# Grouped-query softmax attention with exponentials split over ScalarE and VectorE

A Trainium2 kernel in Tile, and a series of changes to it. Each change is traced through the code, then its result is given.

A Python planner, `Plan`, models the engines' timings and emits a list of events, which `kernel_body` sorts by time and turns into instructions for 64 jobs, one per batch and query head. TensorE computes a chunk's scores into one of three PSUM slots. ScalarE then exponentiates them with `AF.Exp`, or VectorE does so by bit manipulation and a quadratic. The `pv` matmuls multiply the exponentials with `va`, whose extra column of ones yields the softmax sums, into two alternating PSUM banks in groups of seven pieces. `rec` and `norm` then divide into `ost`, and `store` writes each job to `out`. The framework adds the semaphores for data dependencies; the planner's slot and bank bookkeeping decides the order in which instructions are written.

## The reference

~~~python
import numpy as np
def setup_inputs():
    batch, n_q_heads, n_kv_heads, seq, head_dim = (8, 8, 2, 1024, 64)
    return {'q': np.random.randn(batch, n_q_heads, seq, head_dim).astype(np.float32) * 0.1, 'k': np.random.randn(batch, n_kv_heads, seq, head_dim).astype(np.float32) * 0.1, 'v': np.random.randn(batch, n_kv_heads, seq, head_dim).astype(np.float32) * 0.1}
def reference(q: np.ndarray, k: np.ndarray, v: np.ndarray) -> np.ndarray:
    n_q_heads = q.shape[1]
    n_kv_heads = k.shape[1]
    heads_per_group = n_q_heads // n_kv_heads
    head_dim = q.shape[-1]
    scale = 1.0 / np.sqrt(head_dim)
    output = np.zeros_like(q)
    for g in range(n_kv_heads):
        q_start = g * heads_per_group
        q_end = q_start + heads_per_group
        q_group = q[:, q_start:q_end, :, :].copy()
        k_group = k[:, g:g + 1, :, :].copy()
        v_group = v[:, g:g + 1, :, :].copy()
        scores = scale * np.matmul(q_group, k_group.transpose(0, 1, 3, 2))
        scores_max = np.max(scores, axis=-1, keepdims=True)
        attn = np.exp(scores - scores_max)
        attn = attn / (np.sum(attn, axis=-1, keepdims=True) + 1e-08)
        output[:, q_start:q_end, :, :] = np.matmul(attn, v_group)
    return output.astype(np.float32)
import numpy as _np_drawn
_drawn = setup_inputs
def setup_inputs():
    _np_drawn.random.seed(158817809)
    return _drawn()
~~~

## The kernel

This version passes the check below.

~~~python
import math
from contextlib import ExitStack
import concourse.bass as bass
import concourse.tile as tile
from concourse import bass_utils, mybir
from concourse._compat import with_exitstack
from concourse.masks import make_identity
M_START = 5250
M_KREST = 650
M_SWAP = 1600
M_Q1 = 3400
M_QSTEP = 2700
M_WARM = 6400
M_FILL = 40000
M_IDLE = 350
M_DUMMY = 110
M_SEE = 51
M_PAIR = 226
M_PTAIL = 205
M_SWITCH = 93
M_MM = 31.2
M_PVTAIL = 180
M_ACT = 917
M_ATAIL = 107
M_FIX = 66
M_DTAIL = 80
M_DEP = 34
M_D1 = 1.042
M_D2 = 0.521
M_D4 = 0.261
M_REC = 90
M_GP = 850
M_GLATE = 2000
M_GAP = 120
M_RUNWAY = 2200
M_BACK = 3000
M_WAIT = 150
M_TOL = 0
HORIZON = 9000
W_A = 1.0
W_D = .28
W_P = 0
W_LAG = 0
INF = float("inf")
PB = 7
NPIECE = 8
GRAIN = 2
MXD = 2
MORE = 32
TAIL = 2
GC = 0
GQ = 2
STEPS = (("zh", M_D4), ("two", M_D4), ("mul", M_D2), ("add", M_D2))
class Chain:
    def __init__(self, id, nsteps):
        self.id, self.nsteps = id, nsteps
        self.pairs = []
        self.at = 0
        self.parts = 1
        self.cols = 1024
        self.end = 0
    def copy(self):
        c = Chain.__new__(Chain)
        c.__dict__.update(self.__dict__)
        c.pairs = self.pairs[:]
        return c
    def left(self):
        n = len(self.pairs)
        return sum(
            M_FIX + (self.cols if k == "mul" else 1024) * n * r
            for k, r in STEPS[self.at : self.nsteps]
        )
class State:
    LISTS = "nxt dcount pcnt pmax a_of mms slot aq dq out norms lastp".split()
    def copy(self):
        c = State.__new__(State)
        c.__dict__.update(self.__dict__)
        for k in self.LISTS:
            setattr(c, k, getattr(self, k)[:])
        new = {}
        def twin(ch):
            if ch is None:
                return None
            if ch.id not in new:
                new[ch.id] = ch.copy()
            return new[ch.id]
        c.chains = [twin(x) for x in self.chains]
        c.open = twin(self.open)
        c.gq = [(t, twin(x), i) for t, x, i in self.gq]
        c.heads = {k: v[:] for k, v in self.heads.items()}
        c.ev = None
        return c
    def note(self, *e):
        if self.ev is not None:
            self.ev.append(e)
class Plan:
    def __init__(self, nj, npt, nct, nyt):
        self.nj, self.npt, self.nct, self.nyt = nj, npt, nct, nyt
        self.last = (nj - 1) * NPIECE
        self.groups = [(i, min(i + PB, self.last)) for i in range(0, self.last, PB)]
        self.groups += [(self.last, self.last + NPIECE)]
        self.group_of = [g for g, (lo, hi) in enumerate(self.groups) for _ in range(lo, hi)]
        self.qready = [M_START] + [M_START + M_Q1 + M_QSTEP * j for j in range(nj - 1)]
        s = State()
        s.nxt = [0] * nj
        s.dcount = [0] * nj
        s.pcnt = [0] * nj
        s.pmax = [0] * nj
        s.a_of = [0] * nj
        s.mms = [8] * nj
        s.slot = [M_START, M_START + M_KREST, M_START + M_SWAP - 600]
        s.aq, s.dq = [], []
        s.out = [M_START, M_START]
        s.norms, s.gq = [], []
        s.tP = s.tA = M_START
        s.tD = M_START + M_SWAP
        s.tG = M_START + 9000
        s.endA, s.endD = s.tA, s.tD
        s.idleA = s.idleD = s.waste = 0
        s.mode = s.open = s.dlast = None
        s.dend = 0
        s.chains, s.heads, s.nch = [], {}, 0
        s.pc = s.done = s.a = s.used_p = s.used_c = 0
        s.lastp, s.left, s.spare = [INF] * 8, 8, None
        s.placed = 0
        s.end = False
        s.ev = []
        self.run(s)
    def ready(self, s, j, c, t):
        s.pcnt[j] += 1
        s.pmax[j] = max(s.pmax[j], t)
        if j == self.nj - 1:
            s.lastp[c] = t
    def part(self, s, ch, end):
        ch.parts -= 1
        ch.end = max(ch.end, end)
        if not ch.parts:
            for j, c in ch.pairs:
                self.ready(s, j, c, ch.end)
    def act(self, s):
        t = s.tA
        if not s.aq:
            s.tA = max(t, s.tP) + 1
        elif s.aq[0][0] > t:
            s.tA = s.aq[0][0]
        else:
            _, sl, j, c = s.aq.pop(0)
            s.note(t, "act", sl, j, c)
            s.idleA += t - s.endA
            s.tA = s.endA = t + M_ACT
            s.slot[sl] = s.tA + M_ATAIL + M_SEE
            self.ready(s, j, c, s.slot[sl])
    def gpsimd(self, s, t, j):
        g = s.placed + 1
        if 4 * g - 1 <= j < self.nj and 4 * g < self.nj:
            s.placed = g
            s.note(t, "gplace", None, g, None)
            s.tG = t + M_GP
        elif s.gq and s.gq[0][0] <= t and s.tG <= t:
            _, ch, i = s.gq.pop(0)
            s.note(t, "gmul", None, ch.id, i)
            s.tG = t + M_GP
            self.part(s, ch, s.tG + M_SEE + M_GLATE)
    def dve(self, s):
        t, nj, end = s.tD, self.nj, None
        if s.dq and s.dq[0][0] <= t:
            _, sl, j, c = s.dq.pop(0)
            n = len(STEPS) if j >= nj - TAIL else 3
            if s.open and s.open.nsteps != n:
                s.chains.append(s.open)
                s.open = None
            if s.open is None:
                s.open = Chain(s.nch, n)
                s.heads[s.nch] = []
                s.nch += 1
                s.used_c += 1
            ch = s.open
            ch.pairs.append((j, c))
            if j not in s.heads[ch.id]:
                s.heads[ch.id].append(j)
            self.gpsimd(s, t, j)
            s.note(t, "dpass", sl, (ch.id, len(ch.pairs) - 1), (j, c))
            end = t + M_FIX + 1024 * M_D1
            s.slot[sl] = end + M_DTAIL + M_SEE
            s.dlast = (ch.id, 0)
            if len(ch.pairs) == 2:
                s.chains.append(ch)
                s.open = None
        elif s.norms and s.norms[0][0] <= t and s.norms[0][1] == "rec":
            _, _, lo, hi = s.norms[0]
            s.note(t, "rec", (lo, hi), None, None)
            end = t + M_REC
            s.dlast = lo
            s.norms[0] = (end, "norm", lo, hi)
        else:
            best = None
            if s.norms and s.norms[0][0] <= t:
                late = s.dlast == s.norms[0][2]
                best = (late, 5 if late else 0, None)
            for ch in s.chains:
                late = s.dlast == (ch.id, ch.at) and ch.at in (0, 3)
                key = (late, 3 - ch.at, ch)
                if best is None or key[:2] < best[:2]:
                    best = key
            if best:
                at = max(t, s.dend + M_DEP) if best[0] else t
                ch = best[2]
                if ch is None:
                    _, _, lo, hi = s.norms.pop(0)
                    s.note(t, "norm", (lo, hi), None, None)
                    end = at + M_FIX + 64 * (hi - lo) * M_D1
                    s.out[self.group_of[lo] % 2] = end + M_DTAIL + M_SEE
                    s.dlast = None
                    s.end = s.pc == self.last and not s.left and not s.norms
                else:
                    n = len(ch.pairs)
                    kind, rate = STEPS[ch.at]
                    if kind == "zh" and GC and ch.pairs[0][0] < nj - TAIL - 3 and len(s.gq) < GQ:
                        end = at + M_FIX + 1024 * n * rate
                        s.gq += [(end + M_DTAIL + M_SEE, ch, i) for i in range(n)]
                        ch.parts += n
                        ch.cols -= GC
                    cols = ch.cols if kind == "mul" else 1024
                    s.note(t, kind, None, ch.id, n, cols)
                    end = at + M_FIX + cols * n * rate
                    ch.at += 1
                    s.dlast = (ch.id, ch.at)
                    if ch.at == ch.nsteps:
                        s.chains.remove(ch)
                        self.part(s, ch, end + M_DTAIL + M_SEE)
        if end:
            s.idleD += t - s.endD
            s.tD = s.endD = end
            s.dend = end + M_DTAIL
        else:
            s.tD = max(t, s.tP) + 1
            for q in (s.dq, s.norms):
                if q:
                    s.tD = min(s.tD, q[0][0])
    def pick_d(self, s):
        for j in range(s.a, min(self.nj, s.a + 3)):
            if s.nxt[j] < 8 and s.dcount[j] < MXD + (j % MORE == MORE // 2) and self.qready[j] <= s.tP:
                return j
        return None
    def choices(self, s):
        t, nj = s.tP, self.nj
        while s.a < nj and s.nxt[s.a] == 8:
            s.a += 1
        a = s.a
        cold = 2 if t < M_WARM else 1
        free = [x for x in (0, 1, 2) if s.slot[x] <= t]
        runway = s.tA - t + M_ACT * len(s.aq)
        slack = runway - cold * M_PAIR - M_PTAIL - (M_SWITCH if s.mode != "s" else 0)
        can_a = a < nj and len(s.aq) < 2 and self.qready[a] <= t and s.used_p < self.npt
        dj = None
        held = len({ch.id for ch in s.chains} | {x[1].id for x in s.gq})
        if not s.dq and held < self.nyt and (s.open or s.used_c < self.nct):
            if max(s.tD - t, 0) + sum(ch.left() for ch in s.chains) < M_BACK:
                dj = self.pick_d(s)
        s.free, s.dj = free, dj
        can = []
        kind = None
        if free:
            can += ["A"] * can_a + ["D"] * (dj is not None)
            if dj is not None:
                if not can_a:
                    kind = "D"
                elif len(free) > 1 or slack <= M_GAP or s.mode == "s":
                    other = min(s.slot[x] for x in (0, 1, 2) if x != free[0])
                    late = not s.aq and other > s.tA - M_PAIR - M_PTAIL + M_TOL
                    kind = "A" if late or slack <= M_PAIR else "D"
            elif can_a:
                full = len(free) > 1 or s.mode == "s"
                if slack <= M_GAP or (full and runway < M_RUNWAY):
                    kind = "A"
        pv = s.pc < self.last and (
            s.done > 0
            or (
                s.pcnt[s.pc // NPIECE] == 8
                and s.pmax[s.pc // NPIECE] <= t
                and s.out[self.group_of[s.pc] % 2] <= t
            )
        )
        wait = s.mode == "s" and any(t < x <= t + M_WAIT for x in s.slot)
        can += ["V"] * pv + ["W"] * (wait and (can_a or dj is not None))
        if kind is None:
            if wait and (dj is not None or (can_a and runway < M_RUNWAY + M_WAIT)):
                kind = "W"
            elif pv:
                kind = "V"
            elif s.left and a == nj and (free or s.spare is not None) and min(s.lastp) <= t:
                kind = "L"
            elif t < M_FILL and all(x <= t or x > t + M_IDLE for x in s.slot + [self.other(s, t)]):
                kind = "F"
            else:
                kind = "W"
        return kind, [x for x in can if x != kind]
    def other(self, s, t):
        return 0 if s.out[1 - self.group_of[s.pc] % 2] <= t else t + 1
    def turn(self, s, mode):
        if s.mode != mode:
            s.tP += M_SWITCH
            s.waste += M_SWITCH
            s.mode = mode
    def pe(self, s, kind):
        t, nj = s.tP, self.nj
        if kind in "AD":
            self.turn(s, "s")
            sl = s.free[0]
            j = s.a if kind == "A" else s.dj
            c = s.nxt[j]
            s.nxt[j] += 1
            s.note(s.tP, "score", sl, j, c)
            s.tP += M_PAIR * (2 if t < M_WARM else 1)
            s.slot[sl] = INF
            (s.aq if kind == "A" else s.dq).append((s.tP + M_PTAIL, sl, j, c))
            if kind == "A":
                s.a_of[j] += 1
                s.used_p += 1
            else:
                s.dcount[j] += 1
                if j < nj - TAIL:
                    s.mms[j] += 1
        elif kind == "V":
            self.turn(s, "v")
            total = s.mms[s.pc // NPIECE]
            n = min(GRAIN, total - s.done)
            if total - s.done - n < 2:
                n = total - s.done
            s.note(s.tP, "pv", s.pc, s.done, n)
            s.tP += n * M_MM
            s.done += n
            if s.done == total:
                s.done = 0
                s.pc += 1
                lo, hi = self.groups[self.group_of[s.pc - 1]]
                if s.pc == hi:
                    s.out[self.group_of[lo] % 2] = INF
                    s.norms.append((s.tP + M_PVTAIL, "rec", lo, hi))
                if s.pc % NPIECE == 0:
                    j = s.pc // NPIECE - 1
                    s.used_p -= s.a_of[j]
                    for ch in list(s.heads):
                        if j in s.heads[ch]:
                            s.heads[ch].remove(j)
                        if not s.heads[ch] and not (s.open and s.open.id == ch):
                            del s.heads[ch]
                            s.used_c -= 1
        elif kind == "L":
            if s.spare is None:
                s.spare = s.free[0]
                s.slot[s.spare] = INF
            self.turn(s, "v")
            c = min(range(8), key=lambda c: s.lastp[c])
            s.lastp[c] = INF
            s.left -= 1
            s.note(s.tP, "pvl", c, s.left, None)
            s.tP += NPIECE * M_MM
            if not s.left:
                s.norms.append((s.tP + M_PVTAIL, "rec", self.last, self.last + NPIECE))
        elif kind == "F":
            s.note(s.tP, "dummy", 1 - self.group_of[s.pc] % 2, None, None)
            s.tP += M_DUMMY
            s.mode = "v"
        else:
            x = min([x for x in s.slot if x > t] + [max(s.tA, t) + 1, max(s.tD, t) + 1, t + 60])
            s.tP = max(x, t + 5)
            s.waste += s.tP - t
        if s.open and not s.dq and s.a >= nj - 2 and self.pick_d(s) is None:
            s.chains.append(s.open)
            s.open = None
    def step(self, s):
        t = min(s.tP, s.tA, s.tD)
        if t > 1e6:
            raise RuntimeError("the plan does not end")
        if s.tA == t:
            self.act(s)
        elif s.tD == t:
            self.dve(s)
        else:
            return t
        return None
    def cost(self, s, kind, until):
        self.pe(s, kind)
        while min(s.tP, s.tA, s.tD) < until and not s.end:
            if self.step(s):
                self.pe(s, self.choices(s)[0])
        a = s.idleA + max(0, until - s.endA)
        d = s.idleD + max(0, until - s.endD)
        return W_A * a + W_D * d + W_P * s.waste - W_LAG * s.pc
    def run(self, s):
        while not s.end:
            t = self.step(s)
            if t is None:
                continue
            kind, others = self.choices(s)
            if others and HORIZON:
                best = self.cost(s.copy(), kind, t + HORIZON)
                for x in others:
                    c = self.cost(s.copy(), x, t + HORIZON)
                    if c < best - 1:
                        best, kind = c, x
            self.pe(s, kind)
        self.s, self.spare, self.ev = s, s.spare, s.ev
        self.end = max(s.tP, s.tA, s.tD)
        self.ev.sort(key=lambda e: e[0])
@with_exitstack
def kernel_body(
    ctx: ExitStack,
    tc: tile.TileContext,
    q: bass.AP,
    k: bass.AP,
    v: bass.AP,
    out: bass.AP,
):
    nc = tc.nc
    FP32 = mybir.dt.float32
    BF16 = mybir.dt.bfloat16
    U16 = mybir.dt.uint16
    AF = mybir.ActivationFunctionType
    ALU = mybir.AluOpType
    Sync = mybir.DependencyInfo(mybir.DependencyClass.Sync, mybir.DependencyReason.DATA)
    B, H, S, D = q.shape
    G = k.shape[1]
    HPG = H // G
    NC = S // 128
    NH = NC // 2
    HS = S // 2
    NJ = B * H
    scale = 1.0 / math.sqrt(D)
    EXP_A = scale * 128.0 / math.log(2.0)
    EXP_B = 127.0 * 128.0 - 128.0 * math.log2(1.5) - 0.1829
    NPT = 34
    NCT = 8
    NYT = 4
    plan = Plan(NJ, NPT - 2, NCT - 1, NYT - 1)
    dram = ctx.enter_context(tc.tile_pool(name="dram", bufs=1, space=bass.MemoryType.DRAM))
    kvp = ctx.enter_context(tc.tile_pool(name="kvp", bufs=1))
    ktp = ctx.enter_context(tc.tile_pool(name="ktp", bufs=4))
    qp = ctx.enter_context(tc.tile_pool(name="qp", bufs=10))
    vsp = ctx.enter_context(tc.tile_pool(name="vsp", bufs=2))
    pp = ctx.enter_context(tc.tile_pool(name="pp", bufs=NPT))
    yp = ctx.enter_context(tc.tile_pool(name="yp", bufs=NYT))
    ep = ctx.enter_context(tc.tile_pool(name="ep", bufs=NCT))
    zp = ctx.enter_context(tc.tile_pool(name="zp", bufs=NCT))
    rp = ctx.enter_context(tc.tile_pool(name="rp", bufs=4))
    banks = {
        x: ctx.enter_context(tc.tile_pool(name=x, bufs=1, space=bass.MemoryType.PSUM))
        for x in ("sp0", "sp1", "sp2", "op0", "op1")
    }
    ctx.enter_context(tc.manual_schedule())
    sps = [None] * 3
    ops = [None] * 2
    def new_slot(i):
        sps[i] = banks[f"sp{i}"].tile([128, 2, HS], FP32, name=f"sp{i}")
        return sps[i]
    def new_bank(i):
        ops[i] = banks[f"op{i}"].tile([128, 512], FP32, name=f"ops{i}")
        return ops[i]
    RING = PB * NPIECE
    ost = kvp.tile([128, RING, D], FP32, name="ost")
    va = kvp.tile([128, B * G, NH, 2, D + 1], BF16, name="va")
    warm = kvp.tile([128, HS], BF16, name="warm")
    ident = kvp.tile([128, 128], BF16, name="ident")
    nc.vector.memset(warm, 0.0)
    ones = nc.vector.memset(va[:, :, :, :, D : D + 1], 1.0)
    kt, qt, qd, kd, vs = {}, {}, {}, {}, {}
    def cast_q(j):
        b, h = divmod(j, H)
        t = dram.tile([HS, 2 * D], BF16, name=f"qd{j}")
        qd[j] = t
        if j == NJ - 1:
            return nc.gpsimd.dma_start(
                out=t.rearrange("(c p) d -> p c d", p=128), in_=rows(q[b, h], True)
            )
        return nc.gpsimd.dma_start(
            out=t.rearrange("(a x) d -> a (x d)", x=4),
            in_=q[b, h].rearrange("(a x) d -> a (x d)", x=8),
        )
    def cast_k(b, g):
        t = dram.tile([HS, 2 * D], BF16, name=f"kd{b}_{g}")
        kd[(b, g)] = t
        return nc.gpsimd.dma_start(
            out=t.rearrange("(a x) d -> a (x d)", x=4),
            in_=k[b, g].rearrange("(a x) d -> a (x d)", x=8),
        )
    def rows(x, fours=False):
        how = "(p c two) d -> p c (two d)" if fours else "(c p two) d -> p c (two d)"
        return x.rearrange(how, p=128, two=2)
    def load_v(b, g):
        t = vsp.tile([128, NH, 2 * D], FP32, name="vs")
        vs[(b, g)] = t
        return nc.sync.dma_start(out=t, in_=rows(v[b, g], b == g == 0))
    def place_v(b, g):
        return nc.gpsimd.tensor_copy(
            out=va[:, b * G + g, :, :, 0:D],
            in_=vs.pop((b, g)).rearrange("p c (two d) -> p c two d", two=2),
        )
    def turn_k(b, g):
        t = ktp.tile([128, 2, HS], BF16, name="kt")
        kt[(b, g)] = t
        nc.sync.dma_start_transpose(out=t[:, 0:1, :], in_=kd[(b, g)])
    def copy_k(b, g):
        t = kt[(b, g)]
        nc.sync.dma_start(out=t[D : 2 * D, 1, :], in_=t[0:D, 0, :])
        nc.sync.dma_start(out=t[0:D, 1, :], in_=t[D : 2 * D, 0, :])
    def turn_q(j):
        t = qp.tile([128, 1, HS], BF16, name="qt")
        qt[j] = t
        nc.sync.dma_start_transpose(out=t, in_=qd[j])
    need, pvs, done = {}, {}, {}
    places = {}
    for t, kind, x, j, *_ in plan.ev:
        if kind == "score":
            need.setdefault(j, t)
        if kind == "pv":
            pvs.setdefault(x // NPIECE, t)
        if kind == "gplace":
            places[j] = t
    f32 = {x: kvp.tile([128, NH, 2 * D], FP32, name=f"{x}32") for x in "kq"}
    b16 = {x: kvp.tile([128, NH, 2 * D], BF16, name=f"{x}16") for x in "kq"}
    kt[(0, 0)] = ktp.tile([128, 2, HS], BF16, name="kt")
    qt[0] = qp.tile([128, 1, HS], BF16, name="qt")
    k0, q0 = kt[(0, 0)], qt[0]
    def load(e, x, lo, hi):
        src = {"q": q, "k": k}[x][0, 0]
        return e.dma_start(out=f32[x][:, lo:hi], in_=rows(src, True)[:, lo:hi])
    load(nc.sync, "k", 0, 1)
    load(nc.scalar, "q", 0, NH)
    rest = load(nc.sync, "k", 1, NH)
    tc.add_manual_dep(rest.ins, ones.ins.name, Sync, reason="loads in time, not sooner")
    cast_q(1)
    make_identity(nc, ident)
    cast_q(2)
    new_bank(0)
    new_bank(1)
    def dummy(n, cols, bank=1):
        for _ in range(n):
            nc.tensor.matmul(
                ops[bank][:, 0:cols], lhsT=warm[:, 0:128], rhs=warm[:, 0:cols],
                start=True, stop=True,
            )
    dummy(6, HS)
    dummy(1, 128)
    def place(e, x, lo, hi):
        to, src = b16[x][:, lo:hi], f32[x][:, lo:hi]
        if e is nc.vector:
            return e.tensor_copy(out=to, in_=src)
        return e.activation(out=to, in_=src, func=AF.Copy)
    place(nc.vector, "k", 0, 1)
    ins = place(nc.scalar, "q", 0, 2)
    place(nc.vector, "q", 2, NH)
    tc.add_manual_dep(load_v(0, 0).ins, ins.ins.name, Sync, reason="loads in time, not sooner")
    s0, s1, s2 = new_slot(0), new_slot(1), new_slot(2)
    def turn(x, lo, hi, to):
        for c in range(lo, hi):
            nc.tensor.matmul(
                to[:, c * 128 : (c + 1) * 128], lhsT=b16[x][:, c, :], rhs=ident,
                start=True, stop=True,
            )
    turn("q", 0, 2, s1[:, 0])
    turn("q", 2, NH, s0[:, 1])
    turn("k", 0, 1, s0[:, 0])
    h = HS // 2
    nc.scalar.activation(out=q0[:, 0, 0:h], in_=s1[:, 0, 0:h], func=AF.Copy)
    nc.vector.tensor_copy(out=q0[:, 0, h:HS], in_=s0[:, 1, h:HS])
    nc.vector.tensor_copy(out=k0[:, 0, 0:128], in_=s0[:, 0, 0:128])
    place(nc.scalar, "k", 1, NH)
    def rest_k0():
        turn("k", 1, NH, s2[:, 0])
        for lo, hi in ((128, 256), (256, HS)):
            nc.vector.tensor_copy(out=k0[:, 0, lo:hi], in_=s2[:, 0, lo:hi])
    def swap_k0():
        for c in range(NH):
            for half in range(2):
                lo = half * D
                nc.tensor.matmul(
                    ops[0][lo : lo + D, c * 128 : (c + 1) * 128],
                    lhsT=b16["k"][:, c, D - lo : 2 * D - lo], rhs=ident, start=True, stop=True,
                )
        nc.vector.tensor_copy(out=k0[:, 1, :], in_=ops[0])
    turn_q(1)
    ev = list(plan.ev)
    n = len(ev)
    for j in range(NJ):
        b, h = divmod(j, H)
        at = need[j]
        g = h // HPG
        if h % HPG == 0 and j:
            ev.append((at - 19000, "ck", None, (b, g), None))
            ev.append((at - 12500, "tk", None, (b, g), None))
            ev.append((at - 4000, "cp", None, (b, g), None))
            ev.append((places[j // HPG] - 8000, "lv", None, (b, g), None))
        if j == 0:
            ev.append((M_START + 100, "pl", None, (b, g), None))
        if j > 2:
            ev.append((at - 18000, "cq", None, j, None))
        if j > 1:
            ev.append((at - 11000, "tq", None, j, None))
    for x in [e for e in plan.ev if e[1] == "norm"]:
        lo, hi = x[2]
        for j in range(NJ - 1):
            if lo < (j + 1) * NPIECE <= hi:
                ev.append((x[0] + 700, "store", None, j, None))
        if lo >= plan.last:
            ev.append((x[0] + 1, "store", None, NJ - 1, None))
    order = {id(e): i for i, e in enumerate(ev)}
    ev.sort(key=lambda e: (e[0], order[id(e)]))
    pt, yt, et, zt, where = {}, {}, {}, {}, {}
    now = None
    where_s = {}
    exps, stores = [], []
    def flat(t):
        return t.bitcast(BF16).rearrange("p i a b -> p i (a b)")
    def terms(j, par):
        for ci in range(NC):
            c = ci if par == 0 else (ci + NH) % NC
            if (j, c) in where:
                ch, i = where[(j, c)]
                if j < NJ - TAIL:
                    yield ci, et[ch].bitcast(BF16)[:, i, par, :]
                yield ci, zt[ch].bitcast(BF16)[:, i, par, :]
            elif (j, c) in pt:
                yield ci, pt[(j, c)][:, par, :]
    begun = [e[0] for e in ev if e[1] in ("gmul", "gplace")]
    casts = []
    vec, gps = None, None
    def cast(kind, j):
        ins = cast_k(*j) if kind == "ck" else cast_q(j)
        if now:
            tc.add_manual_dep(ins.ins, now.ins.name, Sync, reason="loads in time, not sooner")
    for when, kind, x, j, c, *cols in ev:
        if casts and casts[0][0] < when - 3000:
            cast(*casts.pop(0)[1:])
        if kind in ("ck", "cq"):
            if gps is None or not GC:
                cast(kind, j)
            else:
                casts.append((when, kind, j))
        elif kind in ("gmul", "gplace"):
            if kind == "gplace":
                gps = place_v(*divmod(j, G))
            else:
                z = flat(zt[j])[:, c, 1024 - GC :]
                gps = nc.gpsimd.tensor_tensor(
                    out=z, in0=flat(yt[j])[:, c, 1024 - GC :], in1=z, op=ALU.mult
                )
            tc.add_manual_dep(gps.ins, vec.ins.name, Sync, reason="VectorE needs the port before")
            later = [t for t in begun if t > when]
            if casts and (not later or later[0] > when + 2300):
                cast(*casts.pop(0)[1:])
        elif kind == "tk":
            turn_k(*j)
        elif kind == "cp":
            copy_k(*j)
        elif kind == "tq":
            turn_q(j)
        elif kind == "lv":
            load_v(*j)
        elif kind == "pl":
            place_v(*j)
        elif kind == "score":
            b, h = divmod(j, H)
            t = kt[(b, h // HPG)]
            where_s[(j, c)] = new_slot(x)
            for half in range(2):
                lo = half * D
                ci = (c + NH * half) % NC
                now = nc.tensor.matmul(
                    sps[x][:, half, :],
                    lhsT=t[lo : lo + D, c // NH, ci % NH * 128 : (ci % NH + 1) * 128],
                    rhs=qt[j][lo : lo + D, 0, :],
                    start=True,
                    stop=True,
                )
            if len(where_s) == 1:
                rest_k0()
                swap_k0()
        elif kind == "act":
            p = pp.tile([128, 2, HS], BF16, name="pt")
            pt[(j, c)] = p
            exps.append(nc.scalar.activation(out=p, in_=where_s[(j, c)], func=AF.Exp, scale=scale))
            if len(exps) % (NPT - 6) == 0:
                tc.add_manual_dep(
                    exps[-1].ins, exps[-6].ins.name, Sync, reason="buffers written before"
                )
        elif kind == "dpass":
            ch, i = j
            where[c] = j
            if i == 0:
                yt[ch] = yp.tile([128, 2, 2, HS], U16, name="yt")
            vec = nc.vector.tensor_scalar(
                out=yt[ch][:, i, :, :], in0=where_s[c],
                scalar1=EXP_A, scalar2=EXP_B, op0=ALU.mult, op1=ALU.add,
            )
        elif kind == "zh":
            zt[j] = zp.tile([128, 2, 2, HS], U16, name="zt")
            vec = nc.vector.tensor_scalar(
                out=zt[j][:, 0:c], in0=yt[j][:, 0:c], scalar1=0x7F, scalar2=0x3F00,
                op0=ALU.bitwise_and, op1=ALU.bitwise_or,
            )
        elif kind == "two":
            et[j] = ep.tile([128, 2, 2, HS], U16, name="et")
            vec = ins = nc.vector.tensor_scalar(
                out=et[j][:, 0:c], in0=yt[j][:, 0:c], scalar1=0x7F80, scalar2=None,
                op0=ALU.bitwise_and,
            )
            while stores and stores[0][0] < when - 10000:
                tc.add_manual_dep(ins.ins, stores.pop(0)[1].ins.name, Sync, reason="old stores")
        elif kind == "mul":
            z = flat(zt[j])[:, 0:c, 0 : cols[0]]
            vec = nc.vector.tensor_tensor(
                out=z, in0=flat(yt[j])[:, 0:c, 0 : cols[0]], in1=z, op=ALU.mult
            )
        elif kind == "add":
            z = zt[j].bitcast(BF16)[:, 0:c]
            vec = nc.vector.tensor_tensor(
                out=z, in0=et[j].bitcast(BF16)[:, 0:c], in1=z, op=ALU.add
            )
        elif kind == "pv":
            job, piece = divmod(x, NPIECE)
            b, h = divmod(job, H)
            qs, par = divmod(piece, 2)
            lo = x % PB * (D + 1)
            every = list(terms(job, par))
            if x == plan.groups[plan.group_of[x]][0] and j == 0:
                new_bank(plan.group_of[x] % 2)
            for i in range(j, j + c):
                ci, p = every[i]
                nc.tensor.matmul(
                    ops[plan.group_of[x] % 2][:, lo : lo + D + 1],
                    lhsT=p[:, qs * 128 : (qs + 1) * 128],
                    rhs=va[:, b * G + h // HPG, ci % NH, ci // NH, :],
                    start=(i == 0),
                    stop=(i == len(every) - 1),
                )
        elif kind == "dummy":
            dummy(1, 128, x)
        elif kind == "pvl":
            b, h = divmod(NJ - 1, H)
            first = j == NC - 1
            if first:
                new_slot(plan.spare)
            for i in range(NPIECE):
                par = i % 2
                every = [
                    (ci, p) for ci, p in terms(NJ - 1, par) if ci == (x if par == 0 else (x + NH) % NC)
                ]
                lo = i % 4 * (D + 1)
                for n, (ci, p) in enumerate(every):
                    nc.tensor.matmul(
                        sps[plan.spare][:, i // 4, lo : lo + D + 1],
                        lhsT=p[:, i // 2 * 128 : (i // 2 + 1) * 128],
                        rhs=va[:, b * G + h // HPG, ci % NH, ci // NH, :],
                        start=(first and i % 4 == 0 and n == 0),
                        stop=(j == 0 and n == len(every) - 1),
                        skip_group_check=True,
                    )
        elif kind in ("rec", "norm"):
            lo, hi = x
            n = hi - lo
            r = lo % RING
            if lo < plan.last:
                o = ops[plan.group_of[lo] % 2][:, 0 : n * (D + 1)]
                o = o.rearrange("p (s d) -> p s d", d=D + 1)
                sums = o[:, :, D]
            else:
                o2 = sps[plan.spare][:, :, 0 : 4 * (D + 1)]
                o2 = o2.rearrange("p b (s d) -> p b s d", d=D + 1)
                sums = o2[:, :, :, D]
            if kind == "rec":
                rec = rp.tile([128, NPIECE], FP32, name="rec")
                to = rec[:, 0:n]
                if lo >= plan.last:
                    to = to.rearrange("p (b s) -> p b s", b=2)
                vec = nc.vector.reciprocal(out=to, in_=sums)
            else:
                to, by = ost[:, r : r + n, :], rec[:, 0:n].unsqueeze(2).to_broadcast([128, n, D])
                if lo < plan.last:
                    o = o[:, :, 0:D]
                else:
                    o = o2[:, :, :, 0:D]
                    to = to.rearrange("p (b s) d -> p b s d", b=2)
                    by = by.rearrange("p (b s) d -> p b s d", b=2)
                vec = nc.vector.tensor_tensor(out=to, in0=o, in1=by, op=ALU.mult)
        elif kind == "store":
            b, h = divmod(j, H)
            r = j * NPIECE % RING
            ins = nc.sync.dma_start(
                out=rows(out[b, h], j in (0, NJ - 1)),
                in_=ost[:, r : r + NPIECE, :].rearrange("p (s two) d -> p s (two d)", two=2),
            )
            stores.append((when, ins))
_INS = ['q', 'k', 'v']
_OUTS = [((8, 8, 1024, 64), 'float32')]
def kernel(**inputs):
    import numpy as _np
    import concourse.bacc as _bacc
    import concourse.tile as _tile
    from concourse import mybir as _mybir
    from concourse.bass_utils import run_bass_kernel_spmd as _run
    nc = _bacc.Bacc("TRN2", target_bir_lowering=False, num_devices=1)
    arrays, args = {}, []
    for name in _INS:
        a = _np.ascontiguousarray(inputs[name])
        if a.dtype.kind in "iu":
            a = a.astype(_np.int64)
        arrays[f"in_{name}_dram"] = a
        args.append(nc.dram_tensor(f"in_{name}_dram", a.shape, _mybir.dt.from_np(a.dtype), kind="ExternalInput").ap())
    for i, (shape, dtype) in enumerate(_OUTS):
        dt = _mybir.dt.from_np(_np.dtype(dtype))
        args.append(nc.dram_tensor(f"out_{i}_dram", shape, dt, kind="ExternalOutput").ap())
    with _tile.TileContext(nc) as tc:
        kernel_body(tc, *args)
    r = _run(nc, [arrays], core_ids=[0])
    got = tuple(r.results[0][f"out_{i}_dram"] for i in range(len(_OUTS)))
    return got[0]
~~~

## The check

Each version is built for the chip and then run in the instruction-level simulator with its race detector on. The run must end, and the outputs must be finite and agree with the reference within bounds. A version can fail by a data race (a PSUM bank conflict among them), a semaphore race, a deadlock, NaN or inf, wrong values, a read of memory that it has not written, or a refusal by the build. The simulator fills memory that was never written with NaN and refuses most reads of bytes that still belong to an earlier tile. Tile gives a tile its slot at its first write; tiles of one tag take their slots in the order in which the code first writes them, while other ready work may be reordered; a deadlock over slots is found when the kernel is built.

## Change 1, to the kernel above

This one passes the check and is taken as given; some later changes start from it.

~~~diff
--- before.py
+++ after.py
@@ -30,25 +30,25 @@
 M_D4 = 0.261
 M_REC = 90
 M_GP = 850
-M_GLATE = 2000
+M_GLATE = 1500
 M_GAP = 120
-M_RUNWAY = 2200
-M_BACK = 3000
+M_RUNWAY = 1800
+M_BACK = 2500
 M_WAIT = 150
-M_TOL = 0
-HORIZON = 9000
-W_A = 1.0
+M_TOL = 100
+HORIZON = 5500
+W_A = .72
 W_D = .28
-W_P = 0
+W_P = .3
 W_LAG = 0
 INF = float("inf")
 PB = 7
 NPIECE = 8
 GRAIN = 2
 MXD = 2
-MORE = 32
+MORE = 12
 TAIL = 2
-GC = 0
+GC = 256
 GQ = 2
 STEPS = (("zh", M_D4), ("two", M_D4), ("mul", M_D2), ("add", M_D2))
 class Chain:
@@ -290,13 +290,11 @@
                 kind = "V"
             elif s.left and a == nj and (free or s.spare is not None) and min(s.lastp) <= t:
                 kind = "L"
-            elif t < M_FILL and all(x <= t or x > t + M_IDLE for x in s.slot + [self.other(s, t)]):
+            elif t < M_FILL and all(x <= t or x > t + M_IDLE for x in s.slot):
                 kind = "F"
             else:
                 kind = "W"
         return kind, [x for x in can if x != kind]
-    def other(self, s, t):
-        return 0 if s.out[1 - self.group_of[s.pc] % 2] <= t else t + 1
     def turn(self, s, mode):
         if s.mode != mode:
             s.tP += M_SWITCH
@@ -359,7 +357,7 @@
             if not s.left:
                 s.norms.append((s.tP + M_PVTAIL, "rec", self.last, self.last + NPIECE))
         elif kind == "F":
-            s.note(s.tP, "dummy", 1 - self.group_of[s.pc] % 2, None, None)
+            s.note(s.tP, "dummy", None, None, None)
             s.tP += M_DUMMY
             s.mode = "v"
         else:
@@ -534,11 +532,10 @@
     cast_q(2)
     new_bank(0)
     new_bank(1)
-    def dummy(n, cols, bank=1):
+    def dummy(n, cols):
         for _ in range(n):
             nc.tensor.matmul(
-                ops[bank][:, 0:cols], lhsT=warm[:, 0:128], rhs=warm[:, 0:cols],
-                start=True, stop=True,
+                ops[1][:, 0:cols], lhsT=warm[:, 0:128], rhs=warm[:, 0:cols], start=True, stop=True
             )
     dummy(6, HS)
     dummy(1, 128)
@@ -735,7 +732,7 @@
                     stop=(i == len(every) - 1),
                 )
         elif kind == "dummy":
-            dummy(1, 128, x)
+            dummy(1, 128)
         elif kind == "pvl":
             b, h = divmod(NJ - 1, H)
             first = j == NC - 1
~~~

## Change 2, on top of change 1

~~~diff
--- before.py
+++ after.py
@@ -461,16 +461,12 @@
     warm = kvp.tile([128, HS], BF16, name="warm")
     ident = kvp.tile([128, 128], BF16, name="ident")
     nc.vector.memset(warm, 0.0)
-    ones = nc.vector.memset(va[:, :, :, :, D : D + 1], 1.0)
+    nc.vector.memset(va[:, :, :, :, D : D + 1], 1.0)
     kt, qt, qd, kd, vs = {}, {}, {}, {}, {}
     def cast_q(j):
         b, h = divmod(j, H)
         t = dram.tile([HS, 2 * D], BF16, name=f"qd{j}")
         qd[j] = t
-        if j == NJ - 1:
-            return nc.gpsimd.dma_start(
-                out=t.rearrange("(c p) d -> p c d", p=128), in_=rows(q[b, h], True)
-            )
         return nc.gpsimd.dma_start(
             out=t.rearrange("(a x) d -> a (x d)", x=4),
             in_=q[b, h].rearrange("(a x) d -> a (x d)", x=8),
@@ -520,13 +516,9 @@
     kt[(0, 0)] = ktp.tile([128, 2, HS], BF16, name="kt")
     qt[0] = qp.tile([128, 1, HS], BF16, name="qt")
     k0, q0 = kt[(0, 0)], qt[0]
-    def load(e, x, lo, hi):
-        src = {"q": q, "k": k}[x][0, 0]
-        return e.dma_start(out=f32[x][:, lo:hi], in_=rows(src, True)[:, lo:hi])
-    load(nc.sync, "k", 0, 1)
-    load(nc.scalar, "q", 0, NH)
-    rest = load(nc.sync, "k", 1, NH)
-    tc.add_manual_dep(rest.ins, ones.ins.name, Sync, reason="loads in time, not sooner")
+    for c, n in ((0, 1), (1, NH - 1)):
+        nc.sync.dma_start(out=f32["k"][:, c : c + n], in_=rows(k[0, 0], True)[:, c : c + n])
+    nc.scalar.dma_start(out=f32["q"], in_=rows(q[0, 0], True))
     cast_q(1)
     make_identity(nc, ident)
     cast_q(2)
~~~

The change removes the manual wait of the second `k` load on the `ones` memset, inlines the `load` helper, and drops the separate row layout `cast_q` used for the last job. Two things are to be checked: whether `f32["k"]` is fully loaded before `place` reads it without that wait, and whether the last job's query order in `qd` matches the order its `store` writes to `out`.

`f32["k"]` is a tile of its own in `kvp`, allocated once, so no earlier tenant has to leave it. The two loads write blocks `[:, 0:1]` and `[:, 1:4]`, all `NH` = 4, and the two `place` calls on `"k"` read exactly those ranges. The framework makes each read wait for its load's semaphore. `ones` writes `va`, which neither load touches, so the removed dependency ordered no data.

In job 63, query column 128c + p now holds `q` rows 256c + 2p + two. Its `store` still passes `j in (0, NJ-1)` to `rows`, which puts that result at row 8p + 2c + two. The orders differ: head (7, 7) is stored with its rows permuted, so the result for row 2 lands in row 8.

The inputs hide this. Scores deviate by 0.125 · 8 · 0.01 = 0.01, so all rows lie near one mean of `v` and two rows differ by 1.4% of it. One head in 64 makes that 0.18% of the output's norm, below 2^-8, the largest relative rounding error of the bf16 in which every exponential here is kept, so bounds that allow for bf16 leave room for it.

Verdict: it passes the check.

Result: the version passed the check.

## Change 3, to the kernel above

~~~diff
--- before.py
+++ after.py
@@ -674,7 +674,6 @@
                     stop=True,
                 )
             if len(where_s) == 1:
-                rest_k0()
                 swap_k0()
         elif kind == "act":
             p = pp.tile([128, 2, HS], BF16, name="pt")
@@ -735,7 +734,7 @@
                     stop=(i == len(every) - 1),
                 )
         elif kind == "dummy":
-            dummy(1, 128, x)
+            dummy(1, 128)
         elif kind == "pvl":
             b, h = divmod(NJ - 1, H)
             first = j == NC - 1
@@ -756,6 +755,13 @@
                         stop=(j == 0 and n == len(every) - 1),
                         skip_group_check=True,
                     )
+        elif kind == "half":
+            b, h = divmod(NJ - 1, H)
+            r = plan.last % RING + x * 4
+            (nc.scalar if x else nc.sync).dma_start(
+                out=rows(out[b, h])[:, 2 * x : 2 * x + 2],
+                in_=ost[:, r : r + 4, :].rearrange("p (s two) d -> p s (two d)", two=2),
+            )
         elif kind in ("rec", "norm"):
             lo, hi = x
             n = hi - lo
~~~

The change removes the call to `rest_k0`, lets each planned `dummy` fall back to the default bank 1, and adds a handler for `half` events. Two things are to be checked: whether a `dummy` planned for another bank never overwrites unnormalised pieces in `ops[1]`, and whether columns 128 to 511 of `k0[:, 0]` are written before the score matmuls read them.

A filler is planned while `other` finds the bank outside the current group free, and that bank is noted. `dummy(1, 128)` now writes `ops[1]` also where the note says bank 0, which is the case while an odd group is current and lives in bank 1; `other` vouches for nothing there. Group 1 begins at piece 7, however, and no `pv` is planned before `s.pcnt[0]` is 8. Until all eight chunks of job 0 have been scored, bank 1 holds no piece to lose.

The scores of job 0 read `k0`. The preamble writes `k0[:, 0, 0:128]`, `swap_k0` writes `k0[:, 1, :]`, and only `rest_k0` writes columns 128 to 511 of `k0[:, 0]`. `turn_k` and `copy_k` skip this tile, since their events need a nonzero `j`.

`s.nxt` hands out chunks in order. Chunk 0 stays in columns 0 to 127. Chunk 1 has `c // NH` = 0, and `ci` is 1 and then 5, so both `lhsT` slices cover columns 128 to 255. That matmul reads bytes of `kt` that nothing has written, before any `pv` exists.

Verdict: it reads memory that it has not written, or goes out of bounds.

Result: the version read memory that it had not written, or went out of bounds.

~~~text
RuntimeError: Attempt to read data for sbuf tensor kt_111 (id: 14) accessed memory that's uninitialized
~~~

## Change 4, on top of change 1

~~~diff
--- before.py
+++ after.py
@@ -671,7 +671,6 @@
                     stop=True,
                 )
             if len(where_s) == 1:
-                rest_k0()
                 swap_k0()
         elif kind == "act":
             p = pp.tile([128, 2, HS], BF16, name="pt")
@@ -753,6 +752,13 @@
                         stop=(j == 0 and n == len(every) - 1),
                         skip_group_check=True,
                     )
+        elif kind == "half":
+            b, h = divmod(NJ - 1, H)
+            r = plan.last % RING + x * 4
+            (nc.scalar if x else nc.sync).dma_start(
+                out=rows(out[b, h])[:, 2 * x : 2 * x + 2],
+                in_=ost[:, r : r + 4, :].rearrange("p (s two) d -> p s (two d)", two=2),
+            )
         elif kind in ("rec", "norm"):
             lo, hi = x
             n = hi - lo
~~~

The change removes the call to `rest_k0` after the first score and adds a handler that would store half of the last job's output on a `half` event. Two things are to be checked: whether every column of `k0[:, 0]` that the first jobs' score matmuls read has been written, and whether any `half` event that reaches the handler stores rows in the last job's query order.

Jobs 0 to 3 share `kt[(0, 0)]`, which is `k0`. Three pieces of code fill it: the preamble copies `k0[:, 0, 0:128]`, `swap_k0` fills `k0[:, 1, :]`, and `rest_k0` copies columns 128 to 255 and 256 to 511 of `k0[:, 0]`. The function is still defined, but its only call is gone. The `tk` and `cp` events are appended only for a nonzero `j`, so no transposing load fills the gap.

A score takes `t[lo : lo + D, c // NH, ...]` at block `ci % NH`. Chunk 0 needs block 0, which is written, and chunks 4 to 7 need row 1, which `swap_k0` supplies. Chunk 1 of job 0 needs block 1 of row 0 in both halves, since `ci` is 1 and 5. No writer exists for the framework to order it after, so this matmul reads a part of `kt` that was never filled.

No line notes or appends a `half` event, so the new branch never runs. Its `rows(out[b, h])` would use the order "(c p two)" while `cast_q` gives job 63 "(p c two)"; that second fault stays unreachable.

Verdict: it reads memory that it has not written, or goes out of bounds.

Result: the version read memory that it had not written, or went out of bounds.

~~~text
RuntimeError: Attempt to read data for sbuf tensor kt_111 (id: 14) accessed memory that's uninitialized
~~~
